# A change to a kernel

A Trainium2 kernel in Tile. Each change is traced through the code before it is run; then its result is given, and at the end why.

## The inputs

From the reference program:

~~~python
D_MODEL = 1024
BATCH = 1
SEQ = 512
DEPTH = 2
DEC_BATCH = 1
DEC_SEQ = 256
PAST_LEN = 128
HEAD_DIM = 64
A_WIDTH = D_MODEL // 2
A_HEADS = A_WIDTH // HEAD_DIM
B_WIDTH = D_MODEL - A_WIDTH
IN_AB = 3 * A_WIDTH + 3 * B_WIDTH
DILATED_BRANCHES = ((128, 1), (512, 4), (2048, 16))
CONV_WIDTH = 3
ROPE_THETA = 500000.0
ROPE_DIM = HEAD_DIM // 4
RWKV_HEAD = 64
RWKV_HEADS = D_MODEL // RWKV_HEAD
DECAY_LORA = 64
AAA_LORA = 64
GATE_LORA = 128
GN_EPS = 64e-5
N_MEM = 256
CA_HEADS = 4
CA_HEAD_DIM = D_MODEL // CA_HEADS
FF_RAW = -(-8 * D_MODEL // 3)
D_FF = -(-FF_RAW // 256) * 256
N_EVEN = (DEPTH + 1) // 2
N_ODD = DEPTH // 2
RMS_EPS = 1e-6
NEG_INF = -1e30
kernel_name = 'hybrid_dilated_conv_rwkv7_encoder'
~~~

The reference program's inputs, by name, type and shape:

~~~text
x_prompt: float32 [1, 512, 1024]
x_sample: float32 [1, 256, 1024]
mem_prompt: float32 [1, 256, 1024]
mem_sample: float32 [1, 256, 1024]
norm_mix: float32 [2, 1024]
norm_cross: float32 [2, 1024]
norm_mem: float32 [2, 1024]
norm_ffn: float32 [2, 1024]
norm_final: float32 [1024]
ab_w_in: float32 [1, 1024, 3072]
ab_w_out: float32 [1, 1024, 1024]
ab_conv: float32 [1, 3, 512]
rw_mu: float32 [1, 6, 1024]
rw_wr: float32 [1, 1024, 1024]
rw_wk: float32 [1, 1024, 1024]
rw_wv: float32 [1, 1024, 1024]
rw_wo: float32 [1, 1024, 1024]
rw_w0: float32 [1, 2, 1024]
rw_w1: float32 [1, 2, 1024, 64]
rw_w2: float32 [1, 2, 64, 1024]
rw_a0: float32 [1, 2, 1024]
rw_a1: float32 [1, 2, 1024, 64]
rw_a2: float32 [1, 2, 64, 1024]
rw_g1: float32 [1, 1024, 128]
rw_g2: float32 [1, 128, 1024]
rw_kk: float32 [1, 1024]
rw_ka: float32 [1, 1024]
rw_rk: float32 [1, 16, 64]
rw_lnx_w: float32 [1, 1024]
rw_lnx_b: float32 [1, 1024]
ca_wq: float32 [2, 1024, 1024]
ca_wkv: float32 [2, 1024, 2048]
ca_wo: float32 [2, 1024, 1024]
ffn_wgu: float32 [2, 1024, 5632]
ffn_wdown: float32 [2, 2816, 1024]
~~~

## The kernel

This version passes the check below. Parts that the changes do not touch are left out, as marked.

~~~python
from contextlib import ExitStack, contextmanager
import concourse.bass as bass
import concourse.tile as tile
from concourse import mybir
from concourse.masks import make_identity
F32 = mybir.dt.float32
F32R = mybir.dt.float32r
I32 = mybir.dt.int32
AF = mybir.ActivationFunctionType
OP = mybir.AluOpType
AX = mybir.AxisListType
PSUM = bass.MemoryType.PSUM
D = 1024
KT = 8
SP, SS = 512, 256
T = SP + SS
SEQS = ((0, SP), (SP, T))
# ... lines 18 to 20 left out
class Net:
# ... lines 22 to 26 left out
        self.tp = pool("tp", 2)
# ... lines 28 to 57 left out
    def consts(self):
        nc, a = self.nc, self.a
        self.ident = self.cst.tile([128, 128], F32, name="ident")
# ... lines 61 to 63 left out
        rows, self.col = [], {}
# ... lines 65 to 77 left out
        for t0 in range(0, n_rows, 128):
            n = min(128, n_rows - t0)
            stage = self.tp.tile([128, 128], F32, name="pstage", bufs=1)
            for i, rr in enumerate(rows):
# ... lines 82 to 88 left out
                flat = bass.AP(tensor=f.tensor, offset=f.offset + (lo - i) * 128, ap=[[128, hi - lo], [1, 128]])
                nc.sync.dma_start(stage[lo - t0:hi - t0, :], flat)
            ps = self.psm.tile([128, 128], F32, name="sm")
# ... lines 92 to 96 left out
    def load_x(self, srcs):
        nc = self.nc
        for src, (s0, s1) in zip(srcs, SEQS):
            for t0 in range(s0, s1, 128):
                st = self.ph.tile([128, D], F32, name="xstage", bufs=3)
                nc.sync.dma_start(st, src[t0 - s0:t0 - s0 + 128, :])
                for h in range(2):
                    ps = self.psm.tile([128, 4, 128], F32, name="sm")
# ... lines 105 to 125 left out
    def spread(self, y, n):
        nc = self.nc
        bc = self.big("bc").rearrange("p (t c) -> p t c", t=6)
        nc.vector.tensor_copy(bc[:, :n], y[:, :n].unsqueeze(2).to_broadcast([128, n, 128]))
        ps = self.pmm.tile([128, T], F32, name="mm")
# ... lines 131 to 137 left out
        ps = self.psm.tile([128, 8], F32, name="sm")
# ... lines 139 to 142 left out
    def split(self, src, g=None, n=T, tag="xs", bufs=16):
# ... lines 144 to 154 left out
    def norm_in(self, name, l):
        nc = self.nc
        out, acc = [], None
        for m in range(KT):
            out.append(self.split(self.x[m], self.p(name, l, m)))
            sq = self.big("sq")
# ... lines 161 to 186 left out
    def mm(self, ps, w, xs, start=True, stop=True, seqs=SEQS):
        nc = self.nc
        hi, lo = w
        n = len(xs)
        for k in range(n):
            xh, xl = xs[k]
            wh, wl = hi[:, k, :], lo[:, k, :]
            for s0, s1 in seqs:
                nc.tensor.matmul(ps[:, s0:s1], lhsT=wh, rhs=xh[:, s0:s1], start=start and k == 0, stop=False)
                nc.tensor.matmul(ps[:, s0:s1], lhsT=wh, rhs=xl[:, s0:s1], start=False, stop=False)
                nc.tensor.matmul(ps[:, s0:s1], lhsT=wl, rhs=xh[:, s0:s1], start=False, stop=stop and k == n - 1)
    def ffn(self, l):
# ... lines 199 to 201 left out
        for h0, h1 in ((0, 8), (8, 16), (16, 22)):
            hid = []
            for j in range(h0, h1, 2):
                wg = self.wcols(gu, 0, 8, j * 128, 256)
                wu = self.wcols(gu, 0, 8, DFF + j * 128, 256)
                for i in range(2):
                    pg = self.pmm.tile([128, T], F32, name="mm")
# ... lines 209 to 211 left out
                    th = self.big("th")
                    nc.scalar.activation(th, g, AF.Tanh, scale=0.5)
                    pu = self.pmm.tile([128, T], F32, name="mm")
# ... lines 215 to 219 left out
                    hid.append(self.split(u, tag="hid", bufs=16))
            for m, w in enumerate(self.wcols(dn, h0 * 128, h1 - h0, 0, D)):
                ps = self.pmm.tile([128, T], F32, name="mm")
                self.mm(ps, w, hid)
                nc.vector.tensor_add(self.x[m], self.x[m], ps)
    def mem_kv(self, l):
        nc, a = self.nc, self.a
        ss = self.tp.tile([128, 4], F32, name="mss")
        st = []
        for t in range(4):
            st.append(self.mst.tile([128, D], F32, name="mst", bufs=4))
            nc.sync.dma_start(st[t], a[("mem_prompt", "mem_sample")[t // 2]][(t % 2) * 128:(t % 2) * 128 + 128, :])
            sq = self.mst.tile([128, D], F32, name="msq", bufs=1)
            nc.scalar.activation(sq, st[t], AF.Square, accum_out=ss[:, t:t + 1])
        r = self.rsqrt(ss, 4, RMS_EPS, 1.0 / D)
        for t in range(4):
            nc.vector.tensor_scalar_mul(st[t], st[t], r[:, t:t + 1])
        ms = []
        for m in range(KT):
            ps = self.psm.tile([128, 512], F32, name="sm")
            for t in range(4):
                nc.tensor.transpose(ps[:, t * 128:(t + 1) * 128], st[t][:, m * 128:(m + 1) * 128], self.ident)
            ms.append(self.split(ps, self.p("norm_mem", l, m), 512))
        K = self.kv.tile([128, KT, 512], F32, name="K")
        V = self.kv.tile([128, 4, D], F32, name="V")
        for m, w in enumerate(self.wcols(a["ca_wkv"][l], 0, 8, 0, 2 * D)):
            ps = self.pmm.tile([128, T], F32, name="mm")
            self.mm(ps, w, ms, seqs=((0, 512),))
            if m < KT:
                nc.scalar.copy(K[:, m, :], ps[:, :512])
                continue
            m -= KT
            v = self.big("vT")[:, :512]
            nc.scalar.copy(v, ps[:, :512])
            p2 = self.psm.tile([128, 4, 128], F32, name="sm")
            for t in range(4):
                nc.tensor.transpose(p2[:, t, :], v[:, t * 128:(t + 1) * 128], self.ident)
            nc.vector.tensor_copy(V[:, :, m * 128:(m + 1) * 128], p2)
        return K, V
    def ca(self, l, kv):
# ... lines 260 to 263 left out
        for h in range(4):
            q = []
            for i in range(2):
                ps = self.pmm.tile([128, T], F32, name="mm")
                self.mm(ps, next(wq), xs)
                q.append(self.ph.tile([128, T], F32, name="q", bufs=3))
                nc.vector.tensor_mul(q[i], ps, rstd)
            pT = self.ph.tile([128, 2, T], F32, name="pT", bufs=1)
            for t2 in range(3):
                s = t2 // 2
                ps = self.psm.tile([128, 2, NMEM], F32, name="sm")
# ... lines 275 to 280 left out
                nc.vector.reduce_max(mx, ps, axis=AX.X, negate=True)
# ... lines 282 to 284 left out
                for i in range(2):
                    nc.scalar.activation(p[:, i], ps[:, i], AF.Exp, bias=mx[:, i:i + 1], scale=1.0 / 16,
# ... lines 287 to 290 left out
                p2 = self.psm.tile([128, 2, 2, 128], F32, name="sm")
                for i in range(2):
                    for f in range(2):
                        nc.tensor.transpose(p2[:, f, i, :], p[:, i, f * 128:(f + 1) * 128], self.ident)
                nc.scalar.copy(pT[:, :, t2 * 256:(t2 + 1) * 256], p2.rearrange("p f i t -> p f (i t)"))
            o = []
            for c in range(2):
                ps = self.pmm.tile([128, T], F32, name="mm")
                for s, (s0, s1) in enumerate(SEQS):
                    for f in range(2):
                        nc.tensor.matmul(ps[:, s0:s1], lhsT=V[:, 2 * s + f, (2 * h + c) * 128:(2 * h + c + 1) * 128],
                                         rhs=pT[:, f, s0:s1], start=f == 0, stop=f == 1)
                o.append(self.split(ps, tag="o", bufs=4))
            for m, w in enumerate(self.wcols(a["ca_wo"][l], h * 256, 2, 0, D)):
                ps = self.pmm.tile([128, T], F32, name="mm")
                self.mm(ps, w, o)
                nc.vector.tensor_add(self.x[m], self.x[m], ps)
    def mixer0_tables(self, pool):
# ... lines 309 to 312 left out
        for i in range(2):
            for s0, s1 in SEQS:
                nc.sync.dma_start(self.rot[i][:, s0:s1], a["rot"][i, :, :s1 - s0])
        self.cnt = pool.tile([128, NS], BF, name="cnt")
        self.mask = pool.tile([128, NS], BF, name="mask")
        ph = self.ph
# ... lines 319 to 322 left out
        g = ph.tile([128, NS], F32, name="g2")
        nc.gpsimd.iota(d, pattern=[[1, NS]], base=-384, channel_multiplier=-1)
        nc.vector.tensor_copy(df, d)
        for i, (win, dil) in enumerate(((128, 1), (512, 4), (2048, 16))):
            nc.vector.tensor_scalar(g, df, float(win // 2), None, op0=OP.is_le)
            nc.vector.tensor_scalar(f, df, float(-(win // 2)), None, op0=OP.is_ge)
            nc.vector.tensor_mul(f, f, g)
            if dil > 1:
                nc.vector.tensor_single_scalar(b, d, dil - 1, op=OP.bitwise_and)
                nc.vector.tensor_copy(g, b)
                nc.vector.tensor_scalar(g, g, 0.0, None, op0=OP.is_equal)
# ... lines 334 to 338 left out
        nc.vector.tensor_scalar(self.mask, self.cnt, 0.0, -1e30, op0=OP.is_equal, op1=OP.mult)
    def mixer0(self):
# ... lines 341 to 345 left out
        def proj(col, scale=1.0, tag="t", bufs=6):
            ps = self.pmm.tile([128, T], F32, name="mm")
            self.mm(ps, next(self.wcols(w_in, 0, 8, col, 128)), xs)
            z = self.big("z") if tag == "t" else self.ph.tile([128, T], F32, name="z", tag=tag, bufs=bufs)
            nc.vector.scalar_tensor_tensor(z, ps, scale, rstd, op0=OP.mult, op1=OP.mult)
# ... lines 351 to 358 left out
        for p in range(4):
# ... lines 360 to 363 left out
            for h in range(2):
                ps = self.psm.tile([128, 3, 128], F32, name="sm")
                for i in range(3):
                    nc.tensor.transpose(ps[:, i, :], v[:, (3 * h + i) * 128:(3 * h + i + 1) * 128], self.ident)
                nc.scalar.copy(V[:, 3 * h:3 * h + 3, :], ps)
            py = self.pmm.tile([128, T], F32, name="mm")
            for h in range(2):
                hs = slice(64 * h, 64 * h + 64)
                pts = [self.ph.tile([128, 4, 512], F32, name="pT0", bufs=1), self.ph.tile([128, 2, 256], F32, name="pT1", bufs=1)]
                for s, (s0, s1) in enumerate(SEQS):
                    n = s1 - s0
                    pT = pts[s]
                    for t in range(n // 128):
                        off = 384 - 128 * t
                        ps = self.psm.tile([128, 512], F32, name="sm")
                        nc.tensor.matmul(ps[:, :n], lhsT=q[hs, s0 + t * 128:s0 + t * 128 + 128], rhs=k[hs, s0:s1],
# ... lines 380 to 382 left out
                        nc.vector.tensor_tensor_reduce(e[:, :n], ps[:, :n], mask[:, off:off + n], -1.0, 3e38,
                                                       OP.add, OP.min, mx)
                        nc.scalar.activation(e[:, :n], e[:, :n], AF.Exp, bias=mx, scale=-1.0)
                        den = self.tp.tile([128, 1], F32, name="den0")
                        nc.vector.tensor_tensor_reduce(e[:, :n], e[:, :n], cnt[:, off:off + n], 1.0, 0.0,
                                                       OP.mult, OP.add, den)
                        nc.vector.reciprocal(den, den)
                        nc.vector.tensor_scalar_mul(e[:, :n], e[:, :n], den)
                        p2 = self.psm.tile([128, 4, 128], F32, name="sm")
                        for i in range(n // 128):
                            nc.tensor.transpose(p2[:, i, :], e[:, i * 128:(i + 1) * 128], self.ident)
                        nc.scalar.copy(pT[:, :, t * 128:(t + 1) * 128], p2[:, :n // 128])
                    for i in range(n // 128):
                        nc.tensor.matmul(py[hs, s0:s1], lhsT=V[:, s0 // 128 + i, hs], rhs=pT[:, i, :],
                                         start=i == 0, stop=i == n // 128 - 1)
            ya = self.split(py, tag="y", bufs=8)
            cg = proj(2048 + p * 128)
            h = proj(2560 + p * 128)
            U = self.ph.tile([128, T + 4], F32, name="U")
            yb = proj(1536 + p * 128)
            for i, (s0, s1) in enumerate(SEQS):
                o = 1 + 2 * i
                nc.gpsimd.memset(U[:, s0 + o - 1:s0 + o], 0.0)
                nc.gpsimd.memset(U[:, s1 + o:s1 + o + 1], 0.0)
                nc.vector.tensor_mul(U[:, s0 + o:s1 + o], cg[:, s0:s1], h[:, s0:s1])
                nc.vector.tensor_scalar_mul(h[:, s0:s1], U[:, s0 + o:s1 + o], self.cw(1, p))
                nc.vector.scalar_tensor_tensor(h[:, s0:s1], U[:, s0 + o - 1:s1 + o - 1], self.cw(0, p), h[:, s0:s1],
                                               op0=OP.mult, op1=OP.add)
                nc.vector.scalar_tensor_tensor(h[:, s0:s1], U[:, s0 + o + 1:s1 + o + 1], self.cw(2, p), h[:, s0:s1],
                                               op0=OP.mult, op1=OP.add)
            nc.vector.tensor_mul(h, h, yb)
            ybs = self.split(h, tag="y", bufs=8)
            wa = self.wcols(w_out, p * 128, 1, 0, D)
            wb = self.wcols(w_out, 512 + p * 128, 1, 0, D)
            for m in range(KT):
                ps = self.pmm.tile([128, T], F32, name="mm")
                self.mm(ps, next(wa), [ya], stop=False)
                self.mm(ps, next(wb), [ybs], start=False)
                nc.vector.tensor_add(self.x[m], self.x[m], ps)
    def cw(self, j, p):
        c = self.col["ab_conv"] + 4 * j + p
        return self.par[:, c:c + 1]
    def mixer1_tables(self, c):
# ... lines 426 to 447 stand in the diff
        k0 = self.col["rw_ka"]
        self.ka = c.tile([128, 2, 8], F32, name="ka2")
        nc.vector.tensor_scalar(self.ka[:, 0, :], self.par[:, k0:k0 + 8], 0.5, None, op0=OP.mult)
        nc.vector.tensor_scalar(self.ka[:, 1, :], self.par[:, k0:k0 + 8], -0.5, 1.0, op0=OP.mult, op1=OP.add)
        self.half = c.tile([128, 4, 8], F32, name="half")
        for i, nm in enumerate(("rw_w0", "rw_a0")):
            k0 = self.col[nm]
            nc.vector.tensor_scalar(self.half[:, 2 * i:2 * i + 2, :].rearrange("p a b -> p (a b)"),
                                    self.par[:, k0:k0 + 16], 0.5, None, op0=OP.mult)
    def mixer1_proj(self, dram, lora):
        nc, a = self.nc, self.a
        acc = None
        xsave = []
        for m in range(KT):
            sq = self.big("sq")
            xsave.append(dram.tile([128, T], F32, name=f"xsave{m}"))
            nc.sync.dma_start(xsave[m], self.x[m])
            if acc is None:
                acc = self.nrm.tile([128, T], F32, name="acc", bufs=1)
                nc.scalar.activation(acc, self.x[m], AF.Square)
            else:
                nc.scalar.activation(sq, self.x[m], AF.Square)
                nc.vector.tensor_add(acc, acc, sq)
        rstd = self.rstd(acc)
        xn = []
        for m in range(KT):
            z = self.ph.tile([128, T + 4], F32, name=f"xn{m}")
            xn.append(z)
            for i, (s0, s1) in enumerate(SEQS):
                o = 1 + 2 * i
                nc.gpsimd.memset(z[:, s0 + o - 1:s0 + o], 0.0)
                nc.gpsimd.memset(z[:, s1 + o:s1 + o + 1], 0.0)
                n = z[:, s0 + o:s1 + o]
                nc.vector.scalar_tensor_tensor(n, self.x[m][:, s0:s1], self.p("norm_mix", 1, m), rstd[:, s0:s1],
                                               op0=OP.mult, op1=OP.mult)
                xx = self.x[m][:, s0:s1]
                nc.gpsimd.tensor_add(xx, z[:, s0 + o - 1:s1 + o - 1], z[:, s0 + o + 1:s1 + o + 1])
                nc.vector.scalar_tensor_tensor(xx, xx, 0.5, n, op0=OP.mult, op1=OP.subtract)
        def mixed(i):
            out = []
            for m in range(KT):
                t = self.big("xi")
                for j, (s0, s1) in enumerate(SEQS):
                    o = 1 + 2 * j
                    nc.vector.scalar_tensor_tensor(t[:, s0:s1], self.x[m][:, s0:s1], self.p("rw_mu", i, m),
                                                   xn[m][:, s0 + o:s1 + o], op0=OP.mult, op1=OP.add)
                out.append(self.split(t))
            return out
        def first(w, i):
            raw = self.wp.tile([128, KT, 128], F32, name="wraw", bufs=2)
# ... lines 498 to 501 left out
                nc.sync.dma_start(raw, w.rearrange("(k p) c -> p k c", p=128))
            ps = self.pmm.tile([128, T], F32, name="mm")
            self.mm(ps, next(self.wsplit(raw, KT, 128, 128)), mixed(i))
            return ps
        L = [lora.tile([128, T], F32, name=f"l{n}") for n in "wag"]
        nc.scalar.activation(L[2], first(a["rw_g1"][0], 5), AF.Tanh, scale=0.5)
        nc.vector.tensor_scalar(L[2], L[2], 0.5, 0.5, op0=OP.mult, op1=OP.add)
        nc.scalar.activation(L[0], first(a["rw_w1"][0], 1), AF.Tanh)
        nc.scalar.copy(L[1], first(a["rw_a1"][0], 4))
        rkv = {}
        for n, i, w in (("v", 3, "rw_wv"), ("k", 2, "rw_wk"), ("r", 0, "rw_wr")):
            xs = mixed(i)
            for m, wc in enumerate(self.wcols(a[w][0], 0, 8, 0, D)):
                ps = self.pmm.tile([128, T], F32, name="mm")
                self.mm(ps, wc, xs)
                t = self.big("pt")
                nc.scalar.copy(t, ps)
                rkv[n, m] = dram.tile([128, T], F32, name=f"{n}{m}")
                nc.sync.dma_start(rkv[n, m], t)
# ... lines 521 to 527 stand in the diff
        w = self.tp.tile([128, 16], F32, name="rs_w")
        f = ps.rearrange("p t h -> p (t h)")
        if clamp is None:
            nc.vector.tensor_scalar(w[:, :12], f, scale, eps, op0=OP.mult, op1=OP.add)
        else:
# ... lines 533 to 660 stand in the diff
            tmp = ph.tile([128, 256], F32, name="lt2", bufs=1)
            yield
            for j in range(1, 31):
                n = 31 - j
                m = tmp[:, :n * j].rearrange("p (i c) -> p i c", c=j)
                nc.vector.tensor_mul(m, ln[:, j + 1:, j:j + 1].to_broadcast([128, n, j]), ln[:, j:j + 1, 0:j].to_broadcast([128, n, j]))
                nc.vector.tensor_add(ln[:, j + 1:, 0:j], ln[:, j + 1:, 0:j], m)
                if j % 2:
                    yield
            nc.vector.memset(ln.rearrange("p i j -> p (i j)")[:, 0:1024:33], 1.0)
            X1 = o["X1"] = ph.tile([128, 32, 32], F32, name="X1", bufs=1)
            nc.vector.transpose(XL.rearrange("p u i -> p i u"), ln)
# ... lines 673 to 802 stand in the diff
        weave(prep(0, st[0]))
        weave(inverse(0, st[0]))
# ... lines 805 to 811 stand in the diff
            weave(tail(p, st[p]), *more)
    def mixer1_out(self, xsave, zs):
        nc = self.nc
        z = []
        for m in range(KT):
            t = self.big("zt")
            nc.sync.dma_start(t, zs[m])
            z.append(self.split(t))
        for m in range(KT):
            nc.sync.dma_start(self.x[m], xsave[m])
        for m, w in enumerate(self.wcols(self.a["rw_wo"][0], 0, 8, 0, D)):
            ps = self.pmm.tile([128, T], F32, name="mm")
            self.mm(ps, w, z)
            nc.vector.tensor_add(self.x[m], self.x[m], ps)
    def mixer1(self):
# ... lines 827 to 832 stand in the diff
                    xsave, L, rkv = self.mixer1_proj(dram, lora)
# ... lines 834 to 842 stand in the diff
    def final_norm(self):
        nc = self.nc
        acc = self.nrm.tile([128, T], F32, name="acc", bufs=1)
        for m in range(KT):
            if m == 0:
                nc.scalar.activation(acc, self.x[m], AF.Square)
            else:
                sq = self.big("sq")
                nc.scalar.activation(sq, self.x[m], AF.Square)
                nc.vector.tensor_add(acc, acc, sq)
        rstd = self.rstd(acc)
        for m in range(KT):
            nc.vector.scalar_tensor_tensor(self.x[m], self.x[m], self.p("norm_final", 0, m), rstd, op0=OP.mult, op1=OP.mult)
    def store_x(self, outs):
        nc = self.nc
        for out, (s0, s1) in zip(outs, SEQS):
            for t0 in range(s0, s1, 128):
                st = self.ph.tile([128, D], F32, name="xstage", bufs=3)
                for h in range(2):
                    ps = self.psm.tile([128, 4, 128], F32, name="sm")
                    for i in range(4):
                        nc.tensor.transpose(ps[:, i, :], self.x[4 * h + i][:, t0:t0 + 128], self.ident)
                    nc.any.tensor_copy(st[:, h * 512:(h + 1) * 512], ps)
                nc.sync.dma_start(out[t0 - s0:t0 - s0 + 128, :], st)
def weave(*parts):
    parts = list(parts)
    while parts:
        parts = [g for g in parts if next(g, True) is None]
# ... lines 871 to 908 left out
def kernel(**inputs):
# ... lines 910 to 919 left out
    ys = [nc.dram_tensor(f"out_{i}_dram", (1, n, D), F32, kind="ExternalOutput").ap() for i, n in enumerate((SP, SS))]
# ... lines 921 to 924 left out
~~~

## The check

Each version is built for the chip and then run in the instruction-level simulator with its race detector on. The run must end, and the outputs must be finite and agree with the reference within bounds. A version can fail by a data race, a semaphore race, a deadlock, NaN or inf, wrong values, a read of memory that it has not written, or a refusal by the build. The simulator fills memory that was never written with NaN and refuses most reads of bytes that still belong to an earlier tile. Tile gives a tile its slot at its first write; tiles of one tag take their slots in the order in which the code first writes them, while other ready work may be reordered; a deadlock over slots is found when the kernel is built.

## Change 1, to the kernel above

~~~diff
--- before.py
+++ after.py
@@ -426,22 +426,26 @@
         nc = self.nc
         v = c.tile([128, 128], F32, name="cmp")
         nc.gpsimd.iota(v, pattern=[[1, 128]], base=0, channel_multiplier=-1, allow_small_or_imprecise_dtypes=True)
-        self.tri = c.tile([128, 2, 128], F32, name="tri")
+        tri = c.tile([128, 2, 128], F32, name="tri")
         for d in range(2):
             for r in range(2):
                 for q in range(2):
                     strict = q == d
-                    nc.vector.tensor_scalar(self.tri[64 * r:64 * r + 64, d, 64 * q:64 * q + 64],
+                    nc.vector.tensor_scalar(tri[64 * r:64 * r + 64, d, 64 * q:64 * q + 64],
                                             v[64 * r:64 * r + 64, 64 * q:64 * q + 64],
                                             float(64 * (q - r) + strict), None, op0=OP.is_ge)
         self.blk = c.tile([128, 128], F32, name="blk")
         nc.vector.memset(self.blk, 0.0)
         for h in range(2):
             nc.vector.memset(self.blk[64 * h:64 * h + 64, 64 * h:64 * h + 64], 1.0)
-        self.fold = c.tile([128, 64], F32, name="fold")
-        nc.vector.tensor_scalar(self.fold[64:128, :], v[64:128, 64:128], 0.0, None, op0=OP.is_equal)
-        nc.gpsimd.iota(v, pattern=[[1, 128]], base=0, channel_multiplier=1, allow_small_or_imprecise_dtypes=True)
-        nc.vector.tensor_scalar(self.fold[0:64, :], v[0:64, 0:64], 63.0, None, op0=OP.is_equal)
+        self.tri_a = c.tile([128, 2, 64], F32, name="tri_a")
+        self.tri_r = c.tile([128, 2, 64], F32, name="tri_r")
+        nc.vector.tensor_copy(self.tri_a[:, 0, :], tri[:, 0, 0:64])
+        nc.vector.tensor_copy(self.tri_a[:, 1, :], tri[:, 1, 64:128])
+        nc.vector.tensor_copy(self.tri_r[:, 0, :], tri[:, 0, 64:128])
+        nc.vector.tensor_copy(self.tri_r[:, 1, ::-1], tri[:, 1, 0:64])
+        self.eye2 = c.tile([128, 64], F32, name="eye2")
+        nc.vector.tensor_add(self.eye2, self.ident[:, 0:64], self.ident[:, 64:128])
         self.head0 = c.tile([128, 12, 64], mybir.dt.bfloat16, name="head0")
         nc.vector.memset(self.head0, 1.0)
         nc.vector.memset(self.head0[:, :, 0:1], 0.0)
@@ -521,7 +525,7 @@
         return xsave, L, rkv
     def head_rsqrt(self, sq, eps, scale, clamp=None):
         nc = self.nc
-        ps = self.psm.tile([128, 6, 2], F32, name="sm")
+        ps = self.pe.tile([128, 6, 2], F32, name="e")
         for t in range(6):
             nc.tensor.matmul(ps[:, t, :], lhsT=sq[:, t * 128:(t + 1) * 128], rhs=self.blk[:, 0:128:64],
                              start=True, stop=True)
@@ -533,128 +537,135 @@
             nc.vector.tensor_scalar(w[:, :12], f, clamp, None, op0=OP.max)
         y = self.rsqrt_of(w, 12)
         bc = self.big("bc2").rearrange("p (t h c) -> p t h c", t=6, h=2)
-        nc.vector.tensor_copy(bc, y[:, :12].rearrange("p (t h) -> p t h", h=2).unsqueeze(3).to_broadcast([128, 6, 2, 64]))
-        out = self.pmm.tile([128, T], F32, name="mm")
-        for t in range(6):
-            nc.tensor.transpose(out[:, t * 128:(t + 1) * 128], bc[:, t].rearrange("p h c -> p (h c)"), self.ident)
-        return out
-    def mixer1_scan(self, L, rkv, zs):
+        nc.gpsimd.tensor_copy(bc, y[:, :12].rearrange("p (t h) -> p t h", h=2).unsqueeze(3).to_broadcast([128, 6, 2, 64]))
+        for i in range(2):
+            out = self.pe.tile([128, 384], F32, name="e")
+            for t in range(3):
+                nc.tensor.transpose(out[:, t * 128:(t + 1) * 128], bc[:, 3 * i + t].rearrange("p h c -> p (h c)"), self.ident)
+            yield slice(384 * i, 384 * i + 384), out
+    def mixer1_scan(self, L, rkv, zs, bvs):
         nc, a, ph = self.nc, self.a, self.ph
         KAPPA = 0.6065306597126334
         NC_ = 12
-        self.bigs = ph, 8
+        self.bigs = ph, 7
         t6 = self.big
         c12 = lambda t: t.rearrange("p (c t) -> p c t", c=NC_)
         flat = lambda t: t.rearrange("p a t -> p (a t)")
         lohi = [slice(0, 64), slice(64, 128)]
+        halves = [slice(0, 384), slice(384, 768)]
         quart = lambda d, i: slice(64 * d + 32 * i, 64 * d + 32 * i + 32)
         steps = [(s, s + 4) if s < 8 else (s, s - 8) for s in range(NC_)]
-        X_ = [ph.tile([128, 24, 64], F32, name=f"Xinv{i}") for i in range(1)]
+        groups = [(8, 9), (10, 11), (0, 1), (2, 3), (4, 5), (6, 7)]
+        SA, SR = (1, 2), (3, 0)
+        X = ph.tile([128, 24, 64], F32, name="Xinv")
         XL = ph.tile([128, 32, 32], F32, name="XL")
         nc.vector.memset(XL, 0.0)
-        for X in X_:
-            nc.vector.memset(X, 0.0)
+        nc.vector.memset(X, 0.0)
+        bank = lambda: self.pe.tile([128, 512], F32, name="e")
+        def wide(lhsT, rhs):
+            for c in halves:
+                ps = self.pe.tile([128, 384], F32, name="e")
+                nc.tensor.matmul(ps, lhsT=lhsT, rhs=rhs[:, c], start=True, stop=True)
+                yield c, ps
         def prep(p, o):
             io = {}
-            for n in ("k", "r"):
+            for n in ("k", "r", "v"):
                 io[n] = ph.tile([128, T], F32, name="io" + n, bufs=1)
                 nc.sync.dma_start(io[n], rkv[n, p])
-            k, r = io["k"], io["r"]
-            v2 = ph.tile([128, NC_, 2, 64], F32, name="v2", bufs=2)
-            v = v2[:, :, 1, :]
-            nc.sync.dma_start(v, c12(rkv["v", p]))
-            w2 = ph.tile([128, 3, 128], F32, name="w2r", bufs=3)
+            k, r, v = io["k"], io["r"], io["v"]
+            w2 = ph.tile([128, 2, 128], F32, name="w2r", bufs=2)
             cs = slice(128 * p, 128 * p + 128)
             for i, n in enumerate(("rw_w2", "rw_a2")):
                 for d in range(2):
                     nc.sync.dma_start(w2[64 * d:64 * d + 64, i, :], a[n][0, d][:, cs])
-            nc.sync.dma_start(w2[:, 2, :], a["rw_g2"][0][:, cs])
             kk = t6("kk")
             nc.scalar.activation(kk, k, AF.Copy, scale=self.p("rw_kk", 0, p))
             sq = t6("kksq")
             nc.scalar.activation(sq, kk, AF.Square)
             yield
-            AR, BK = [], []
+            AR = ph.tile([128, NC_, 4, 64], F32, name="AR", bufs=2)
+            BK = []
             dec = ph.tile([128, 2, NC_], F32, name="dec", bufs=2)
-            o.update(AR=AR, BK=BK, dec=dec, v2=v2, w2=w2)
+            o.update(AR=AR, BK=BK, dec=dec)
             ks = None
             def second(i, d):
                 rows = lohi[d]
-                ps = self.pmm.tile([128, T], F32, name="mm")
-                for s0, s1 in SEQS:
-                    nc.tensor.matmul(ps[:, s0:s1], lhsT=w2[rows, i, :], rhs=L[i][rows, s0:s1], start=True, stop=True)
                 th = t6("th")
-                nc.scalar.activation(th[:, ::-1] if d else th, ps, AF.Tanh, scale=0.5, bias=self.half[:, 2 * i + d, p:p + 1])
+                for c, ps in wide(w2[rows, i, :], L[i][rows]):
+                    to = th[:, ::-1][:, c] if d else th[:, c]
+                    src = ps
+                    if d:
+                        to = th[:, T - c.stop:T - c.start][:, ::-1]
+                    nc.scalar.activation(to, src, AF.Tanh, scale=0.5, bias=self.half[:, 2 * i + d, p:p + 1])
                 return th
             for d in range(2):
                 rv = (lambda t: t[:, ::-1]) if d else (lambda t: t)
                 sg = second(0, d)
-                nc.vector.tensor_scalar(sg, sg, 0.5, 0.5, op0=OP.mult, op1=OP.add)
+                nc.scalar.activation(sg, sg, AF.Copy, scale=0.5, bias=0.5)
                 cu = t6("cu")
                 nc.vector.tensor_tensor_scan(cu, self.head0.rearrange("p c t -> p (c t)"), sg, 0.0, OP.mult, OP.add)
                 yield
-                E = ph.tile([128, NC_ * 65], F32, name="E", tag="t", bufs=8).rearrange("p (c t) -> p c t", c=NC_)
-                nc.vector.memset(E[:, :, 0:1], 1.0)
+                E = ph.tile([128, NC_ * 65], F32, name="E", tag="t", bufs=7).rearrange("p (c t) -> p c t", c=NC_)
+                nc.gpsimd.memset(E[:, :, 0:1], 1.0)
                 nc.scalar.activation(E[:, :, 1:65], c12(cu), AF.Exp, scale=-KAPPA)
-                Ei = t6("Ei")
+                Ei = cu
                 nc.scalar.activation(Ei, cu, AF.Exp, scale=KAPPA)
-                nc.vector.tensor_copy(dec[:, d, :], E[:, :, 64])
+                nc.gpsimd.tensor_copy(dec[:, d, :], E[:, :, 64])
                 if d == 0:
-                    rn = self.head_rsqrt(sq, 0.0, 1.0, 1e-24)
                     nkk = kk
-                    nc.vector.scalar_tensor_tensor(nkk, kk, -1.0, rn, op0=OP.mult, op1=OP.mult)
-                yield
-                ar = ph.tile([128, NC_, 2, 64], F32, name=f"ar{d}", bufs=2)
+                    for c, rn in self.head_rsqrt(sq, 0.0, 1.0, 1e-24):
+                        nc.vector.scalar_tensor_tensor(nkk[:, c], kk[:, c], -1.0, rn, op0=OP.mult, op1=OP.mult)
+                yield
                 bk = ph.tile([128, NC_, 2, 64], F32, name=f"bk{d}", bufs=2)
-                nc.gpsimd.tensor_mul(ar[:, :, d, :], c12(rv(nkk)), E[:, :, 0:64])
-                nc.gpsimd.tensor_mul(ar[:, :, 1 - d, :], c12(rv(r)), E[:, :, 1:65])
+                for c0, c1, s0 in ((4, 12, 0), (0, 4, 8)) if d else ((0, 12, 0),):
+                    n = slice(s0, s0 + c1 - c0)
+                    nc.gpsimd.tensor_mul(AR[:, n, SA[d], :], c12(rv(nkk))[:, c0:c1], E[:, c0:c1, 0:64])
+                    to = AR[:, n, SR[d], :]
+                    nc.gpsimd.tensor_mul(to[:, :, ::-1] if d else to, c12(rv(r))[:, c0:c1], E[:, c0:c1, 1:65])
                 th = second(1, d)
                 yield
                 ka = t6("kka")
                 nc.vector.scalar_tensor_tensor(ka, th, 1.0, rv(nkk), op0=OP.add, op1=OP.mult)
                 nc.vector.scalar_tensor_tensor(bk[:, :, d, :], c12(ka), -0.5, c12(Ei), op0=OP.mult, op1=OP.mult)
                 nc.scalar.activation(th, th, AF.Identity, scale=self.ka[:, 0, p:p + 1], bias=self.ka[:, 1, p:p + 1])
-                nc.vector.tensor_mul(th, th, rv(k))
+                yield
+                nc.gpsimd.tensor_mul(th, th, rv(k))
                 nc.vector.tensor_mul(bk[:, :, 1 - d, :], c12(th), c12(Ei))
                 if d == 0:
                     ks = th
                 else:
                     nc.gpsimd.tensor_add(ks, ks, th[:, ::-1])
-                AR.append(ar)
                 BK.append(bk)
                 yield
             nc.gpsimd.tensor_mul(ks, ks, r)
             rk = self.tp.tile([128, 128], F32, name="rk")
             nc.vector.tensor_scalar_mul(rk, self.blk, self.p("rw_rk", 0, p))
-            ps = self.pmm.tile([128, T], F32, name="mm")
-            for s0, s1 in SEQS:
-                nc.tensor.matmul(ps[:, s0:s1], lhsT=rk, rhs=ks[:, s0:s1], start=True, stop=True)
-            bv = ph.tile([128, T], F32, name="bv", bufs=3)
-            nc.vector.tensor_mul(c12(bv), c12(ps), v)
-            o["bv"] = bv
+            bv = t6("bv")
+            for c, ps in wide(rk, ks):
+                nc.vector.tensor_mul(bv[:, c], ps, v[:, c])
+            nc.sync.dma_start(bvs[p], bv)
             yield
-            o["G"] = G = ph.tile([128, NC_, 2, 2, 128], F32, name="G", bufs=2)
-            for s, cd in enumerate(steps):
-                for h in range(2):
-                    ps = self.pg.tile([128, 2, 128], F32, name="pg")
+        def within(o, g, slot, tri, out):
+            for h in range(2):
+                ps = self.pg.tile([128, 2, 2, 64], F32, name=f"g{h}")
+                for j, s in enumerate(g):
                     for d in range(2):
-                        nc.tensor.matmul(ps[:, d, :], lhsT=flat(BK[d][lohi[h], cd[d]]), rhs=flat(AR[d][lohi[h], cd[d]]),
+                        c = steps[s][d]
+                        nc.tensor.matmul(ps[:, j, d, :], lhsT=flat(o["BK"][d][lohi[h], c]), rhs=o["AR"][lohi[h], s, slot[d], :],
                                          start=True, stop=True)
-                    nc.vector.tensor_mul(G[:, s, h], ps, self.tri)
-                if s % 2:
-                    yield
-            for q in range(4):
-                d, f = q // 2, (q % 2) * 32
-                qs = slice(32 * q, 32 * q + 32)
-                nc.scalar.copy(XL[qs, 0:24, :].rearrange("p (s h) i -> p s h i", h=2),
-                               G[qs, :, :, d, 64 * d + f:64 * d + f + 32])
-            nc.scalar.copy(v2[:, 0:8, 0, :], v[:, 0:8, :][:, ::-1, ::-1])
-            nc.scalar.copy(v2[:, 8:12, 0, :], v[:, 8:12, :][:, ::-1, ::-1])
-            for d in range(2):
-                nc.gpsimd.tensor_mul(BK[d].rearrange("p c a t -> p c (a t)"), BK[d].rearrange("p c a t -> p c (a t)"),
-                                     dec[:, d, :].unsqueeze(2).to_broadcast([128, NC_, 128]))
-            yield
+                nc.vector.tensor_mul(out[:, :, h], ps, tri.unsqueeze(1).to_broadcast([128, 2, 2, 64]))
         def inverse(p, o):
+            o["Ga"] = []
+            for i, g in enumerate(groups):
+                ga = ph.tile([128, 2, 2, 2, 64], F32, name="Ga", bufs=12)
+                within(o, g, SA, self.tri_a, ga)
+                o["Ga"].append(ga)
+                for q in range(4):
+                    d, f = q // 2, (q % 2) * 32
+                    qs = slice(32 * q, 32 * q + 32)
+                    nc.scalar.copy(XL[qs, 4 * i:4 * i + 4, :].rearrange("p (s h) i -> p s h i", h=2),
+                                   ga[qs, :, :, d, f:f + 32])
+                yield
             ln = ph.tile([128, 32, 32], F32, name="lane", bufs=1)
             o["ln"] = ln
             nc.vector.transpose(ln, XL.rearrange("p u i -> p i u"))
@@ -673,130 +684,161 @@
             nc.vector.transpose(X1.rearrange("p u j -> p j u"), ln.rearrange("p i j -> p j i"))
             yield
         def merge(p, o):
-            ln, X1, G = o["ln"], o["X1"], o["G"]
-            X = o["X"] = X_[0]
+            ln, X1, Ga = o["ln"], o["X1"], o["Ga"]
             for q in range(4):
                 qs, f = slice(32 * q, 32 * q + 32), (q % 2) * 32
-                nc.vector.tensor_copy(X[qs, :, f:f + 32], XL[qs, 0:24, :])
+                nc.scalar.copy(X[qs, :, f:f + 32], XL[qs, 0:24, :])
             Y = ln[:, 0:24, :]
-            ps = self.pmm.tile([128, 24, 32], F32, name="mm")
-            for s in range(NC_):
+            for hf in range(2):
+                ps = self.pe.tile([128, 12, 32], F32, name="e")
+                for u in range(12):
+                    i, j, h = 3 * hf + u // 4, u // 2 % 2, u % 2
+                    for d in range(2):
+                        nc.tensor.matmul(ps[quart(d, 1), u, :], lhsT=Ga[i][quart(d, 0), j, h, d, 32:64],
+                                         rhs=X1[quart(d, 0), 12 * hf + u, :], start=True, stop=True,
+                                         tile_position=(64 * d, 64 * d + 32))
                 for d in range(2):
-                    for h in range(2):
-                        nc.tensor.matmul(ps[quart(d, 1), 2 * s + h, :], lhsT=G[quart(d, 0), s, h, d, quart(d, 1)],
-                                         rhs=X1[quart(d, 0), 2 * s + h, :], start=True, stop=True,
-                                         tile_position=(64 * d, 64 * d + 32))
-            for d in range(2):
-                nc.scalar.copy(Y[quart(d, 1)], ps[quart(d, 1)])
-            yield
-            ps = self.pmm.tile([128, 24, 32], F32, name="mm")
-            for s in range(NC_):
+                    nc.scalar.copy(Y[quart(d, 1), 12 * hf:12 * hf + 12], ps[quart(d, 1)])
+                yield
+            for hf in range(2):
+                ps = self.pe.tile([128, 12, 32], F32, name="e")
+                for u in range(12):
+                    for d in range(2):
+                        nc.tensor.matmul(ps[quart(d, 0), u, :], lhsT=Y[quart(d, 1), 12 * hf + u, :],
+                                         rhs=XL[quart(d, 1), 12 * hf + u, :], start=True, stop=True,
+                                         tile_position=(64 * d + 32, 64 * d))
                 for d in range(2):
-                    for h in range(2):
-                        nc.tensor.matmul(ps[quart(d, 0), 2 * s + h, :], lhsT=Y[quart(d, 1), 2 * s + h, :],
-                                         rhs=XL[quart(d, 1), 2 * s + h, :], start=True, stop=True,
-                                         tile_position=(64 * d + 32, 64 * d))
-            for d in range(2):
-                nc.scalar.copy(X[quart(d, 0), :, 32:64], ps[quart(d, 0)])
-            yield
-        def chain(p, o):
-            G, X, AR, BK, dec, v2 = o["G"], o["X"], o["AR"], o["BK"], o["dec"], o["v2"]
-            yt = o["yt"] = ph.tile([128, NC_, 128], F32, name="yt", bufs=1)
-            order = [(q, i) for i in range(8) for q in ((0, 1) if i < 4 else (0,))]
-            st = [None, None]
-            def mm(o, lhsT, rhs, start=False):
-                nc.tensor.matmul(o, lhsT=lhsT, rhs=rhs, start=start, stop=False, skip_group_check=True)
-            def ahead(q, i):
-                s = i + 8 * q
-                cd = steps[s]
-                last = i == (7, 3)[q]
-                bt = None
-                if not last:
-                    ps = self.psm.tile([128, 2, 128], F32, name="sm")
+                    nc.scalar.copy(X[quart(d, 0), 12 * hf:12 * hf + 12, 32:64], ps[quart(d, 0)])
+                yield
+        def scan(p, o):
+            AR, BK, dec, Ga = o["AR"], o["BK"], o["dec"], o["Ga"]
+            v2 = ph.tile([128, NC_, 2, 64], F32, name="v2", bufs=1)
+            v = v2[:, :, 1, :]
+            nc.sync.dma_start(v, c12(rkv["v", p]))
+            nc.scalar.copy(v2[:, 0:8, 0, :], v[:, 0:8, :][:, ::-1, ::-1])
+            nc.scalar.copy(v2[:, 8:12, 0, :], v[:, 8:12, :][:, ::-1, ::-1])
+            y = o["y"] = t6("y")
+            S0 = None
+            ybank = None
+            for i, g in enumerate(groups):
+                ga = Ga[i]
+                s0 = g[0]
+                first, lastg = s0 in (0, 8), s0 in (6, 10)
+                gr = ph.tile([128, 2, 2, 2, 64], F32, name="Gr", bufs=3)
+                within(o, g, SR, self.tri_r, gr)
+                uv = ph.tile([128, 2, 2, 128], F32, name="uv", bufs=3)
+                ps = self.pe.tile([128, 2, 128], F32, name="e")
+                for j, s in enumerate(g):
+                    nc.tensor.transpose(ps[:, j, :], flat(v2[:, s]), self.ident)
+                for d in range(2):
+                    nc.scalar.copy(uv[lohi[1 - d], :, d, :], ps[lohi[1 - d]])
+                bt = ph.tile([128, 2, 2, 128], F32, name="BT", bufs=2)
+                ps = self.pe.tile([128, 2, 2, 128], F32, name="e")
+                for j, s in enumerate(g):
                     for d in range(2):
-                        nc.tensor.transpose(ps[:, d, :], flat(BK[d][:, cd[d]]), self.ident)
-                    bt = ph.tile([128, 2, 128], F32, name="BT", bufs=4)
-                    nc.scalar.copy(bt, ps)
-                uv = ph.tile([128, 2, 128], F32, name="UV", bufs=4)
-                ps = self.psm.tile([128, 128], F32, name="sm")
-                nc.tensor.transpose(ps, flat(v2[:, s]), self.ident)
-                for d in range(2):
-                    nc.scalar.copy(uv[lohi[1 - d], d, :], ps[lohi[1 - d], :])
-                return bt, uv
-            nxt = ahead(*order[0])
-            for n, (q, i) in enumerate(order):
-                s = i + 8 * q
-                cd = steps[s]
-                bt, uv = nxt
-                if n + 1 < len(order):
-                    nxt = ahead(*order[n + 1])
-                yield
-                last = i == (7, 3)[q]
-                S0 = st[q]
-                C = self.pc.tile([128, 512], F32, name="C")
-                P = C[:, 0:256].rearrange("p (d v) -> p d v", d=2)
-                U = C[:, 256:384]
-                Sp = C[:, 384:512].rearrange("p (d v) -> p d v", d=2)
-                for d in range(2):
-                    for h in range(2):
-                        mm(P[lohi[d], d, lohi[h]], G[lohi[1 - d], s, h, d, lohi[d]], uv[lohi[1 - d], d, lohi[h]], h == 0)
-                if S0 is not None:
-                    for d in range(2):
-                        mm(P[:, d, :], flat(AR[d][:, cd[d]]), S0[:, d, :])
-                R = ph.tile([128, 128], F32, name="R", bufs=3)
-                nc.scalar.copy(R[lohi[0]], P[lohi[0], 0, :])
-                nc.vector.tensor_copy(R[lohi[1]], P[lohi[1], 1, :])
-                for d in range(2):
-                    for h in range(2):
-                        mm(U[lohi[d], lohi[h]], X[lohi[d], 2 * s + h, :], R[lohi[d], lohi[h]])
-                nc.scalar.copy(uv[lohi[0], 0, :], U[lohi[0]])
-                nc.vector.tensor_copy(uv[lohi[1], 1, :], U[lohi[1]])
-                if not last:
+                        nc.tensor.transpose(ps[:, j, d, :], flat(BK[d][:, steps[s][d]]), self.ident)
+                nc.scalar.copy(bt, ps)
+                yield
+                ps = self.pe.tile([128, 2, 2, 128], F32, name="e")
+                for j, s in enumerate(g):
+                    nc.tensor.transpose(ps[:, j, 0, :], flat(AR[:, s, 1:3]), self.ident)
+                for j in range(2):
                     for h in range(2):
                         for d in range(2):
-                            mm(Sp[lohi[h], d, :], bt[:, d, lohi[h]], uv[:, d, lohi[h]])
-                    S1 = ph.tile([128, 2, 128], F32, name="S", bufs=4)
-                    if S0 is None:
-                        nc.gpsimd.memset(S1, 0.0)
+                            nc.tensor.matmul(ps[lohi[d], j, 1, lohi[h]], lhsT=ga[lohi[1 - d], j, h, d, :],
+                                             rhs=uv[lohi[1 - d], j, d, lohi[h]], start=True, stop=True)
+                ra = ph.tile([128, 2, 2, 128], F32, name="RA", bufs=2)
+                nc.scalar.copy(ra, ps)
+                yield
+                ps = self.pe.tile([128, 2, 2, 128], F32, name="e")
+                for j in range(2):
+                    for h in range(2):
+                        for d in range(2):
+                            nc.tensor.matmul(ps[lohi[d], j, :, lohi[h]], lhsT=X[lohi[d], 4 * i + 2 * j + h, :],
+                                             rhs=ra[lohi[d], j, :, lohi[h]], start=True, stop=True)
+                xa = ph.tile([128, 2, 128], F32, name="Xa", bufs=2)
+                nc.scalar.copy(xa, ps[:, :, 0, :])
+                for d in range(2):
+                    nc.vector.tensor_copy(uv[lohi[d], :, d, :], ps[lohi[d], :, 1, :])
+                yield
+                tq = []
+                for d in range(2):
+                    ps = self.pe.tile([128, 2, 2, 64], F32, name="e")
+                    for j in range(2):
                         for h in range(2):
-                            nc.vector.tensor_copy(S1[lohi[h], :, lohi[h]], Sp[lohi[h]])
+                            nc.tensor.matmul(ps[lohi[h], 0, j, :], lhsT=xa[lohi[d], j, lohi[h]], rhs=bt[lohi[d], j, d, lohi[h]],
+                                             start=True, stop=True)
+                            nc.tensor.matmul(ps[lohi[h], 1, j, :], lhsT=xa[lohi[d], j, lohi[h]], rhs=gr[lohi[d], j, h, d, :],
+                                             start=True, stop=True)
+                    t = ph.tile([128, 2, 2, 64], F32, name="TQ", bufs=4)
+                    nc.vector.tensor_add(t[:, 0], ps[:, 0], self.eye2.unsqueeze(1).to_broadcast([128, 2, 64]))
+                    nc.vector.tensor_add(t[:, 1], ps[:, 1], AR[:, s0:s0 + 2, SR[d], :])
+                    tq.append(t)
+                yield
+                z = self.pz.tile([128, 2, 2, 64], F32, name="z")
+                if ybank is None:
+                    ybank = self.py.tile([128, 512], F32, name="y")
+                    ynew = [True, True]
+                base = 8 if s0 >= 8 else 0
+                for j, s in enumerate(g):
+                    end = lastg and j == 1
+                    if not end:
+                        for d in range(2):
+                            for h in range(2):
+                                nc.tensor.matmul(z[lohi[h], j, d, :], lhsT=bt[:, j, d, lohi[h]], rhs=uv[:, j, d, lohi[h]],
+                                                 start=j == 0 and d == 0, stop=False, skip_group_check=True)
+                    for d in range(2):
+                        n = s if d == 0 else 11 - steps[s][1]
+                        cols = slice(64 * (n - base), 64 * (n - base) + 64)
+                        for h in range(2):
+                            nc.tensor.matmul(ybank[lohi[h], cols], lhsT=uv[:, j, d, lohi[h]], rhs=gr[:, j, h, d, :],
+                                             start=ynew[h], stop=False, skip_group_check=True)
+                            ynew[h] = False
+                for j, s in enumerate(g):
+                    end = lastg and j == 1
+                    if first and j == 0:
+                        S0 = None
+                    if S0 is not None:
+                        if not end:
+                            for d in range(2):
+                                for h in range(2):
+                                    nc.tensor.matmul(z[lohi[h], j, d, :], lhsT=tq[d][lohi[h], 0, j, :], rhs=S0[lohi[h], d, :],
+                                                     start=False, stop=False, skip_group_check=True)
+                        for d in range(2):
+                            n = s if d == 0 else 11 - steps[s][1]
+                            cols = slice(64 * (n - base), 64 * (n - base) + 64)
+                            for h in range(2):
+                                nc.tensor.matmul(ybank[lohi[h], cols], lhsT=S0[lohi[h], d, :], rhs=tq[d][lohi[h], 1, j, :],
+                                                 start=False, stop=False, skip_group_check=True)
+                    if not end:
+                        S0 = ph.tile([128, 2, 64], F32, name="S", bufs=4)
+                        nc.scalar.activation(S0[:, 0, :], z[:, j, 0, :], AF.Copy, scale=dec[:, 0, steps[s][0]:steps[s][0] + 1])
+                        nc.vector.tensor_scalar_mul(S0[:, 1, :], z[:, j, 1, :], dec[:, 1, steps[s][1]:steps[s][1] + 1])
+                    yield
+                if lastg:
+                    if base:
+                        nc.scalar.copy(y[:, 512:768], ybank[:, 0:256])
                     else:
-                        for d in range(2):
-                            nc.gpsimd.tensor_mul(S1[:, d, :], S0[:, d, :], dec[:, d, cd[d]:cd[d] + 1].to_broadcast([128, 128]))
-                        for h in range(2):
-                            nc.vector.tensor_add(S1[lohi[h], :, lohi[h]], S1[lohi[h], :, lohi[h]], Sp[lohi[h]])
-                    st[q] = S1
-                for d in range(2):
-                    for h in range(2):
-                        mm(P[lohi[1 - d], d, lohi[h]], G[:, s, h, d, lohi[1 - d]], uv[:, d, lohi[h]])
-                for d in range(2):
-                    nat = cd[0] if d == 0 else 11 - cd[1]
-                    nc.scalar.copy(yt[lohi[1 - d], nat, :], P[lohi[1 - d], d, :])
-                yield
+                        nc.scalar.copy(y[:, 0:512], ybank)
+                    ybank = None
         def tail(p, o):
-            yt, w2, bv = o["yt"], o["w2"], o["bv"]
-            ps = self.pmm.tile([128, T], F32, name="mm")
-            for c in range(NC_):
-                nc.tensor.matmul(ps[:, 64 * c:64 * c + 64], lhsT=yt[:, c, :], rhs=self.fold, start=True, stop=True)
-            y = t6("y")
-            nc.scalar.copy(y, ps)
-            yield
-            ps = self.pmm.tile([128, T], F32, name="mm")
-            for s0, s1 in SEQS:
-                nc.tensor.matmul(ps[:, s0:s1], lhsT=self.blk, rhs=y[:, s0:s1], start=True, stop=True)
-            nc.vector.scalar_tensor_tensor(y, ps, -1.0 / 64, y, op0=OP.mult, op1=OP.add)
+            y = o["y"]
+            bv = t6("bv2")
+            nc.sync.dma_start(bv, bvs[p])
+            g2 = ph.tile([128, 128], F32, name="g2", bufs=2)
+            nc.sync.dma_start(g2, a["rw_g2"][0][:, 128 * p:128 * p + 128])
+            for c, ps in wide(self.blk, y):
+                nc.vector.scalar_tensor_tensor(y[:, c], ps, -1.0 / 64, y[:, c], op0=OP.mult, op1=OP.add)
             sq = t6("ysq")
             nc.scalar.activation(sq, y, AF.Square)
             yield
-            rn = self.head_rsqrt(sq, 64e-5, 1.0 / 64)
-            nc.vector.tensor_mul(y, y, rn)
+            for c, rn in self.head_rsqrt(sq, 64e-5, 1.0 / 64):
+                nc.vector.tensor_mul(y[:, c], y[:, c], rn)
             nc.scalar.activation(y, y, AF.Identity, scale=self.p("rw_lnx_w", 0, p), bias=self.p("rw_lnx_b", 0, p))
             nc.gpsimd.tensor_add(y, y, bv)
             yield
-            ps = self.pmm.tile([128, T], F32, name="mm")
-            for s0, s1 in SEQS:
-                nc.tensor.matmul(ps[:, s0:s1], lhsT=w2[:, 2, :], rhs=L[2][:, s0:s1], start=True, stop=True)
-            nc.vector.tensor_mul(y, y, ps)
+            for c, ps in wide(g2, L[2]):
+                nc.vector.tensor_mul(y[:, c], y[:, c], ps)
             nc.sync.dma_start(zs[p], y)
             yield
         st = [{} for _ in range(KT)]
@@ -805,7 +847,7 @@
         weave(merge(0, st[0]), prep(1, st[1]))
         for p in range(KT):
             more = [inverse(p + 1, st[p + 1])] if p + 1 < KT else []
-            weave(chain(p, st[p]), *more)
+            weave(scan(p, st[p]), *more)
             more = [merge(p + 1, st[p + 1])] if p + 1 < KT else []
             if p + 2 < KT:
                 more.append(prep(p + 2, st[p + 2]))
@@ -827,6 +869,7 @@
         tc = self.tc
         with tc.tile_pool(name="spill", bufs=1, space=bass.MemoryType.DRAM) as dram:
             zs = [dram.tile([128, T], F32, name=f"zs{m}") for m in range(KT)]
+            bvs = [dram.tile([128, T], F32, name=f"bvs{m}") for m in range(KT)]
             with tc.tile_pool(name="lora", bufs=1) as lora:
                 self.mixer1_tables(lora)
                 with self.dense(), self.phase():
@@ -834,9 +877,9 @@
                 self.close_x()
                 with ExitStack() as c:
                     pool = lambda name, bufs: c.enter_context(tc.tile_pool(name=name, bufs=bufs, space=PSUM, reuse_waits="tile"))
-                    self.pmm, self.psm, self.pc, self.pg = pool("pw", 1), pool("ps2", 1), pool("pc", 3), pool("pgp", 2)
+                    self.pe, self.pg, self.pz, self.py = pool("pe", 4), pool("pgp", 1), pool("pz", 1), pool("py", 1)
                     with self.phase():
-                        self.mixer1_scan(L, rkv, zs)
+                        self.mixer1_scan(L, rkv, zs, bvs)
                 self.open_x()
             with self.dense():
                 self.mixer1_out(xsave, zs)
~~~

### Trace

1. Hunks in order.
   - Tables: `self.tri` becomes a local `tri`, split into `tri_a` and `tri_r`. `fold` goes and `eye2` arrives.
   - `head_rsqrt`: becomes a generator giving two 384-column PSUM tiles of tag "e". Its broadcast moves to Pool.
   - `mixer1_scan`: tag "t" drops from 8 to 7 buffers. `prep` fills one `AR` indexed by step, and `bv` goes to DRAM `bvs`.
   - `G` splits into `Ga` (12 buffers) and `Gr` (3).
   - `inverse` and `merge` index by group; `chain` becomes `scan` with banks `z` and `ybank`; `tail` reloads `bv` and `g2`.
   - Pools: pe 4, pgp 1 (tags g0, g1), pz 1, py 1.

2. PSUM space. 4 + 2 + 1 + 1 = 8 banks. The largest tiles, `[128, 2, 2, 128]` and `[128, 512]` in fp32, are 2048 bytes, one bank. Each `wide` matmul writes 384 columns, under 512. It fits exactly.

3. SBUF. Removed: `G` 49152 bytes, `bv` 9216, `yt` 6144, one `v2` 6144, one "t" slot 3120. Added: `Ga` 24576, `Gr` 6144, `RA` 4096, `TQ` 4096, `Xa` 2048, `iov` 3072, and about 2 KiB more for `uv`. The scan phase shrinks. The lora pool grows about 1 KiB; its neighbours are partly left out, so no total is formed.

4. Masks. The a columns lay in half d and the r columns in half 1-d. `tri_a` takes 0:64 for d=0 and 64:128 for d=1; `tri_r` takes the opposite halves, reversed for d=1. All of `tri` is written by the eight `tensor_scalar` calls. `eye2[p,c]` is 1 where p mod 64 equals c. `self.ident` is allocated in `consts` and already feeds transposes. Consistent.

5. Is every `AR` slot written? d=0 writes slots 1 and 3 for steps 0:12. d=1 writes slots 2 and 0, chunks 4:12 to steps 0:8 and chunks 0:4 to steps 8:12. `steps[0]=(0,4)`, `steps[7]=(7,11)`, `steps[8]=(8,0)`, `steps[11]=(11,3)`: these agree. Only r is reversed for d=1, matching `tri_r[:, 1, ::-1]`.

6. `second` with d=1: columns 0:384 go to `th[:, 384:768]` reversed, so column 0 lands at 767; columns 384:768 go to 0:384 reversed. Full reversal, all written. The first `to` for d=1 is overwritten and harmless. `Ei = cu` overwrites `cu` only after `E` has read it, an order Tile tracks.

7. Could seven "t" slots deadlock? `prep` peaks with kk, kksq, cu, E, bc2: 5. In d=1 it holds kk, ks, cu, th, ka: 5. Woven with `tail`, round 1 leaves y, bv2, ysq, kk, kksq: 5; round 2 adds tail's bc2: 6, and then `tail` keeps only y. Next, `prep` adds sg and cu: 5. In round 3 y finishes while `prep` holds 5. The peak is 6 of 7. `scan` needs only y, since `prep` has ended.

8. Other slots. `Ga`: six of pair p plus six from `inverse(p+1)` make 12 of 12; `inverse(p+2)` starts after `scan(p)` has ended. `AR`, `bk` and `dec` have two, and `prep(p+2)` comes after `scan(p)`. Every "e" tile is evacuated before the next weave yield. g0 and g1 are each read by their `tensor_mul` before reuse. No cycle appears.

9. Group indices. `inverse` puts group i, step j, head h at unit 4i+2j+h. `merge` with hf=1, u=5 gives i=4, j=0, h=1: unit 17 = 4·4+1. `scan` uses `4 * i + 2 * j + h`. The same unit. `X` keeps its zero in rows `quart(d,1)`, columns 0:32, from the one memset.

10. Row tiles in one bank: can two TensorE writes collide? The Trainium skill's PSUM page reports collision errors for different row tiles of one tiling mode in one bank × quadrant. `within` uses rows `lohi[h]` with 128 output partitions, and its bank is `name=f"g{h}"`, one row tile per bank. R0 takes rows 1-d to output quadrants of d; the X product takes rows d to quadrants of d; the state terms of `z` and `ybank` take rows h to quadrants of h. The `tq` bank holds a single d. `merge` pairs each row tile with its own quadrant. No quadrant receives two row tiles of one tiling mode; K=128 operations use all rows, a different tiling mode from the K=64 ones.

11. Accumulation bits. In `z`, start is set at j=0, d=0 for each h: quadrants 0-1, then 2-3. The remaining blocks find clear bits and overwrite; the `tq[d]` terms then add. `ybank` uses `ynew[h]` once per bank life. Base 8: step 8 gives n=8 and n=11, step 11 gives n=11 and n=8, columns 0:256. Base 0: n=s and 7-s, columns 0:512. The second direction to reach a column adds, as intended. Nothing clears either bank between. This matches that page's rule on groups sharing a bank.

12. First and last steps. At s=8 and s=0, `S0 = None`, so `z[:,0]` holds only the uv product. At s=11 and s=7, `end` skips the `z` writes for j=1 and no `S0` reads them. The y copies cover 512:768 and 0:512.

13. Is the algebra the old one? Old: U = Xᵀ(Gv + A·S), S' = dec·S + (dec·B)ᵀ[U, v]. New: `xa` = XᵀA and `tq[:,0]` = xaᵀB + I, whose transpose applied to S gives S + BᵀXᵀA·S. `dec` then scales the whole of `z`, replacing the removed BK scaling. `tq[:,1]` = xaᵀ·Gr + r, which with `lhsT=S0` yields yᵀ directly. The b rows sit at `lohi[d]` in both `bt` and `gr`. For d=1 the reversed r gives natural time, replacing `fold`.

14. Are `uv`'s bytes complete? Rows `lohi[1-d]` come from the v transposes, rows `lohi[d]` from the X product, both before the K=128 reads. `v2[:, s, 0]` is chunk 7-s (or 19-s) reversed, as before.

15. Engine rules. Pool's new operands (`bc2`, `E`, `dec`, `th`, `AR`) are all SBUF. VectorE's two-input operations take at most one PSUM operand. ScalarE and VectorE both read `z` in one bank; Tile serializes same-bank pairs of engines. `AF.Copy` with scale and immediate bias is an affine that ACTIVATE provides. `bvs[p]` is written by DMA in `prep(p)` and read in `tail(p)`, both as tracked tiles.

16. Weighing. No fault was found. The riskiest new access is the shared `ybank`, where two directions accumulate in mixed order; `start=ynew[h]` followed by `ynew[h] = False` closes it. Remaining doubt lies in rounding from the split state product, reversed-pattern slicing in the builder, and lora-pool space. The forecast is a pass.

Verdict before the run: it passes the check (chance of passing: 83 in 100).

### Result

The version passed the check.

## Why change 1 passed

A near version deadlocked:

~~~text
DeadlockException: Deadlock detected!
Tile v2_13167 (needed by I-13168, InstDMACopy from kernel.py::717) is waiting for a slot of tag 'v2' (without tag= or offset=, a tile's tag is its name) of pool 'ph' (bufs=1); all of that tag's slots are held by v2_12035.
Tile g2_15131 (needed by I-15132, InstDMACopy from kernel.py::829) is waiting for a slot of tag 'g2' (without tag= or offset=, a tile's tag is its name) of pool 'ph' (bufs=2); all of that tag's slots are held by g2_12867, g2_13999.
[cut]
~~~

From that version to this one:

~~~diff
--- before.py
+++ after.py
@@ -658,5 +658,5 @@
             o["Ga"] = []
             for i, g in enumerate(groups):
-                ga = ph.tile([128, 2, 2, 2, 64], F32, name="Ga", bufs=8)
+                ga = ph.tile([128, 2, 2, 2, 64], F32, name="Ga", bufs=12)
                 within(o, g, SA, self.tri_a, ga)
                 o["Ga"].append(ga)
~~~

The easiest place to break was the slot count of `Ga`. `weave(scan(p), inverse(p + 1))` runs while pair p still owns its six `Ga` tiles, one per entry of `groups`, and `inverse(p + 1)` writes one more per round, six in all. `scan` last reads group 0's tile in its second round, in the `lhsT=ga[lohi[1 - d], j, h, d, :]` matmuls. Group 1's tile comes one group, six yields, later, in round 8. With `bufs=8`, rounds 1 and 2 fill the slots, round 3 can take group 0's, and round 4 asks for a tenth tile while group 1's is still to be read. With `bufs=12`, 6 + 6 fit without any release.

The near version differs only in that number. Its message does not name `Ga`, and part is cut. `v2_13167` waits for `v2_12035`, and a third `g2` waits for two earlier ones. Both ids step by 1132 per pair, so these look like later pairs queued behind one `scan` that never finished. The closing edge is likely `inverse`'s `within`: it holds a single-buffered `g0` or `g1` bank until its `tensor_mul` gets a `Ga` slot, while `scan` needs the same tags for `Gr`. That tiles of one tag are first written in code order comes from the check's description.

The trace in hindsight. The forecast was right. Step 8 decided it: "six of pair p plus six from `inverse(p+1)` make 12 of 12", with `inverse(p+2)` starting only after `scan(p)` ends. The near version's deadlock at `bufs=8` bears that count out, though step 16 named `ybank` as the riskiest access rather than this one. The pass settles step 16's doubts on rounding, on the reversed slices in the builder and on lora-pool space. Step 3 formed no lora total because neighbouring lines are left out. The simulator's pass leaves the chip's own behaviour for the bank sharing of steps 10 and 11 open (not run).

To carry over. When a per-pair tile is split into per-group tiles and the next pair's producer is woven with this pair's consumer, count both pairs' tiles against `bufs`, round by round, and check which single-buffered PSUM tags the waiting producer holds.
